# A change to a kernel

A Trainium2 kernel in raw Bass. Each change is traced through the code before it is run; then its result is given, and at the end why.

## The inputs

From the reference program:

~~~python
D_MODEL = 1024
BATCH = 1
SEQ = 1024
DEPTH = 1
PLE_DIM = 256
MLA_HEADS = 4
QK_NOPE_DIM = 128
QK_ROPE_DIM = 64
QK_HEAD_DIM = QK_NOPE_DIM + QK_ROPE_DIM
V_HEAD_DIM = 128
Q_LORA_RANK = 256
KV_LORA_RANK = 128
ROPE_THETA = 10000.0
MLA_WIDTH = MLA_HEADS * V_HEAD_DIM
Q_BLOCK = 128
MLSTM_HEADS = 4
MLSTM_HEAD_DIM = 128
MLSTM_WIDTH = MLSTM_HEADS * MLSTM_HEAD_DIM
CONV_WIDTH = 4
CHUNK = 64
D_MIX = MLA_WIDTH + MLSTM_WIDTH
IN_SIZES = (Q_LORA_RANK, KV_LORA_RANK, QK_ROPE_DIM, MLSTM_WIDTH, MLSTM_WIDTH, MLSTM_WIDTH, MLSTM_WIDTH, MLSTM_HEADS, MLSTM_HEADS)
D_IN = sum(IN_SIZES)
D_FF = ((8 * D_MODEL + 3 * 256 - 1) // (3 * 256)) * 256
EPS = 1e-6
N_MIXERS = 2
POOL_EXPAND = 2
D_POOL = POOL_EXPAND * D_MODEL
POOL_WINDOWS = (2, 4, 8, 16)
N_POOL_GROUPS = len(POOL_WINDOWS)
POOL_GROUP = D_POOL // N_POOL_GROUPS
HEAD_DIM = 64
N_HEADS = D_MODEL // HEAD_DIM
N_KV = 4
HPG = N_HEADS // N_KV
D_ATT = N_HEADS * HEAD_DIM
D_KV = N_KV * HEAD_DIM
N_BRANCH = 3
def setup_inputs(seed=0):
    out = dict(first_inputs(seed))
    for name, value in second_inputs(seed + 1).items():
        if name != "x":
            out[name + "_2"] = value
    return out
def setup_inputs(seed=0):
    import zlib
    import numpy as np
    out = dict(_drawn_inputs(seed))
    spreads = {}
    factors = {'q_norm': 5.979,
     'kv_norm': 3.629,
     'conv_b': 18.407,
     'gate_bias_i': 200.0,
     'ln_g_2': 21.896,
     'ln_b_2': 22.506,
     'pool_scale_2': 73.297,
     'mlstm_norm': 7.061}
    for name, (base, spread) in spreads.items():
        noise = np.random.default_rng([zlib.crc32(name.encode()), seed]).standard_normal(out[name].shape)
        drawn = base * np.exp(spread * noise) if base else spread * noise
        out[name] = __import__('jax').numpy.asarray(drawn.astype(out[name].dtype))
    for name, factor in factors.items():
        out[name] = (out[name] * factor).astype(out[name].dtype)
    return out
~~~

## The kernel

This version passes the check below. Parts that the changes do not touch are left out, as marked.

~~~python
from contextlib import ExitStack
import concourse.bass as bass
from concourse import mybir
F32 = mybir.dt.float32
F32R = mybir.dt.float32r
I32 = mybir.dt.int32
ACT = mybir.ActivationFunctionType
ALU = mybir.AluOpType
AX = mybir.AxisListType
P = 128
S = 1024
D = 1024
HALF = 512
TB = S // P
# ... lines 15 to 27 left out
MH_SCALE = 128.0 ** -0.5
# ... lines 29 to 57 left out
def build(nc, a, out):
    ctx = ExitStack()
    with ctx:
# ... lines 61 to 188 left out
        vo = at("vo", [P, TB, P + 1], O1)
# ... lines 190 to 192 left out
        e_buf, d_t, inter, s_t, q_in, k_w = (
            at(name, [P, 2, P], O2 + 544 + KB * j)
            for j, name in enumerate(("e_buf", "d_t", "inter", "s_t", "q_in", "k_w")))
# ... lines 196 to 274 left out
        ps = ctx.enter_context(nc.psum_tensor("ps", [P, 8, HALF], F32))
# ... lines 276 to 312 left out
        st_full, mk_full, e_ready, dt_ready, ib_ready, st_ready, mk_nat, kw_ready, qin_ready = map(sem, (
            "st_full", "mk_full", "e_ready", "dt_ready", "ib_ready", "st_ready", "mk_nat", "kw_ready", "qin_ready"))
        num_full, num_taken, cn_full, cn_done = map(sem, (
            "num_full", "num_taken", "cn_full", "cn_done"))
# ... lines 317 to 515 left out
        def sp_program(sp):
# ... lines 517 to 640 left out
            for h in range(HEADS - 1):
                sp.wait_ge(up_full, FULL_HEAD[h])
                head_weights(h + 1)
                sp.wait_ge(dt_ready, 8 * h + 8)
# ... lines 645 to 871 left out
        def pool_program(pool):
# ... lines 873 to 921 left out
            def chunk_exponents(h, i):
                if i == 0:
                    pool.wait_ge(head_g, 48 * h + 48)
                if i >= 2:
                    pool.wait_ge(dt_ready, 8 * h + i - 1)
                g.tensor_tensor(e_buf[:, i % 2, :], r_b[:, i * P:(i + 1) * P], causal_t[:], ALU.add).then_inc(e_ready, 1)
            def carried_queries(h, i):
                pool.wait_ge(ib_ready, 8 * h + i + 1)
                if i >= 2:
                    pool.wait_ge(num_full, 8 * h + i - 1)
                g.tensor_tensor(q_in[:, i % 2, :], m_queries(h)[:, i * P:(i + 1) * P], inter[:, i % 2, :],
                                ALU.mult).then_inc(qin_ready, 1)
# ... lines 934 to 1130 left out
        def pe_program(pe):
            mm, tr = nc.tensor.matmul, nc.tensor.transpose
# ... lines 1133 to 1135 left out
            def three(out_ap, terms, start=True, stop=True, onto=False):
                n = 3 * len(terms)
                j = 0
                for lh, ll, rh, rl in terms:
                    for l, r in ((lh, rh), (lh, rl), (ll, rh)):
                        last = mm(out_ap, l, r, start=(start and j == 0), stop=(stop and j == n - 1), skip_group_check=onto)
# ... lines 1142 to 1164 left out
            for _ in range(15):
                mm(ps[:, 0, 0:P], ones[:], ones[:], start=True, stop=True)
# ... lines 1167 to 1169 left out
            for _ in range(6):
                mm(ps[:, 0, 0:P], ones[:], ones[:], start=True, stop=True)
            QUARTER = S // 4
            def spread_columns(q):
# ... lines 1174 to 1177 left out
                mm(ps[:, SPREAD_BANK, 0:QUARTER], ones[:], spread[:, cs], start=True, stop=True).then_inc(gain_spread, 1)
            def first_terms(ks):
                for k in ks:
                    if k % 2 == 0:
                        pe.wait_ge(rows_split, k // 2 + 1)
                    for m in range(2):
                        w_h = wcols(0, k, m)[0]
                        mm(quarter_out(0, m), w_h, u_hi[:, k, 0:QUARTER], start=(k == 0), stop=False)
                        mm(quarter_out(0, m), w_h, u_lo[:, k, 0:QUARTER], start=False, stop=False)
            def first_low_terms(ks):
                for k in ks:
                    for m in range(2):
                        mm(quarter_out(0, m), wcols(0, k, m)[1], u_hi[:, k, 0:QUARTER], start=False, stop=(k == KD - 1))
            def in_quarter(q, spread_at=None):
                ts = slice(q * QUARTER, (q + 1) * QUARTER)
                for k in range(KD):
                    if k % 2 == 0:
                        pe.wait_ge(rows_split, 4 * q + k // 2 + 1)
                    for m in range(2):
                        w_h, w_l = wcols(0, k, m)
                        mm(quarter_out(q, m), w_h, u_hi[:, k, ts], start=(k == 0), stop=False)
                        mm(quarter_out(q, m), w_h, u_lo[:, k, ts], start=False, stop=False)
                        last = mm(quarter_out(q, m), w_l, u_hi[:, k, ts], start=False, stop=(k == KD - 1))
# ... lines 1201 to 1231 left out
            for j in range(4):
                cs = slice((j % 2) * HALF, (j % 2 + 1) * HALF)
                mm(ps[:, j, :], ones_r[:], sq_hi[:, j // 2, cs], start=True, stop=False)
                mm(ps[:, j, :], ones_r[:], sq_lo[:, j // 2, cs], start=False, stop=True).then_inc(in_full, 1)
# ... lines 1236 to 1277 left out
                        pe.wait_ge(up_taken, TAKEN_V[n])
                    latent_rows(ps[:, n, :], wqn_hi, wqn_lo, slice(0, NOPE), n).then_inc(up_full, 1)
            def up_rotary(pair, n, parts=(0, 1)):
                if 0 in parts:
                    pe.wait_ge(heads_split, SPLIT_HEAD[pair] if pair else 1)
                if pair == 0:
                    pe.wait_ge(c11_ready, IN_QUADS - 1)
                    pe.wait_ge(quad_summed, 4 * (IN_QUADS - 1))
                elif 0 in parts:
                    pe.wait_ge(probs_done, 8 * n + 7)
                else:
                    pe.wait_ge(st_ready, 8 * n + 8)
                for e in parts:
                    latent_rows(ps[:, turned_bank(pair, n, e), :], wqr_hi, wqr_lo, slice(P * e, P * e + P), n).then_inc(up_full, 1)
            def up_keys(h):
                for n in range(2):
                    if h == 0:
                        pe.wait_ge(up_taken, TAKEN_V[2 + n])
                    elif n == 0:
                        pe.wait_ge(num_taken, 8 * h)
                        pe.wait_ge(cn_done, 7 * h)
                    elif KEY_BANK[h][n] == 4:
                        pe.wait_ge(o_taken, 8 * h)
                    ts = slice(n * HALF, (n + 1) * HALF)
                    three(ps[:, KEY_BANK[h][n], :], [(wk_hi[:], wk_lo[:], c_kv_hi[:, ts], c_kv_lo[:, ts])]).then_inc(up_full, 1)
            def chunk_rows(h):
                if h == HEADS - 1:
                    pe.wait_ge(heads_split, LAST_ROWS)
                else:
                    pe.wait_ge(mqkv_ready, 1)
                pe.wait_ge(up_split, 4 * h + 2)
                for t in range(TB - 1):
                    last = tr(ps[:, t // 4, (t % 4) * P:(t % 4 + 1) * P], m_keys(h)[:, t * P:(t + 1) * P], ident[:])
                    if t in (3, TB - 2):
                        last.then_inc(mk_full, 1)
            def head_rows(h, banks):
                pe.wait_ge(hs_ready, h + 1)
                for t in range(TB):
                    last = tr(ps[:, banks[t // 4], (t % 4) * P:(t % 4 + 1) * P], h_nat[:, t, 0:P], ident[:])
                    if t % 4 == 3:
                        last.then_inc(ht_full, 1)
            def scores(h, s):
                i = Q_ORDER[s]
                blk, o = slice(i * P, (i + 1) * P), score_bank(i)
                if s >= 2 and h == HEADS - 1:
                    pe.wait_ge(p_ready, probs_scaled(h, s - 2))
                elif s >= 2:
                    pe.wait_ge(probs_done, 8 * h + s - 1)
                edge = HALF - o % HALF
                for c0, c1 in ((0, min(edge, (i + 1) * P)), (edge, (i + 1) * P)):
                    if c0 >= c1:
                        continue
                    cs = slice(c0, c1)
                    passes = ((q_n_hi[:, blk], k_n_hi[:, cs]), (q_n_hi[:, blk], k_n_lo[:, cs]), (q_n_lo[:, blk], k_n_hi[:, cs]),
                              (q_stack[:, blk], k_pe_hi[:, cs]), (q_stack[:, blk], k_pe_lo[h % 2][:, cs]))
                    for j, (q, k) in enumerate(passes):
                        last = mm(psf[:, o + c0:o + c1], q, k, start=(j == 0), stop=(j == 4))
                    if i == TB - 1 and c0 == 0 and h < HEADS - 1:
                        last.then_inc(s_half, 1)
                last.then_inc(s_full, 1)
            def probs_transposed(h, s):
                n = Q_ORDER[s] + 1
                pe.wait_ge(p_ready, probs_scaled(h, s) - s % 2)
                if s == 0:
                    pe.wait_ge(dve_head, h + 1)
                else:
                    pe.wait_ge(pt_taken, 8 * h + s)
                for j in range(n):
                    if s % 2 and j == n // 2:
                        pe.wait_ge(p_ready, probs_scaled(h, s))
                    last = tr(psf[:, 1024 + j * P:1024 + (j + 1) * P],
                              probs[:, s % 2, j * P:(j + 1) * P], ident[:])
                last.then_inc(pt_full, 1)
            def values(h, s):
                i = Q_ORDER[s]
                pe.wait_ge(pt_taken, 8 * h + s + 1)
                if s >= 1:
                    pe.wait_ge(o_taken, 8 * h + s)
                for j in range(i + 1):
                    last = mm(ps[:, 4, 0:P], v_rows(h, j), probs_t[:, j, :], start=(j == 0), stop=(j == i))
# ... lines 1358 to 1377 stand in the diff
                pe.wait_ge(up_split, 4 * h + 4)
                pe.wait_ge(qp_ready, TURN_LOW[h] - (h == HEADS - 1))
                if h in (1, 2):
                    pe.wait_ge(qp_ready, TURN_READ[1, h - 1])
                chunk_scores(h, 0)
                scores(h, 0)
                pe.wait_ge(mk_nat, 2 * h + 2)
                if h == HEADS - 1:
                    pe.wait_ge(up_taken, TAKEN_HEAD[h])
                    pe.wait_ge(qp_ready, TURN_LOW[h])
                for s in range(TB):
                    if s + 1 < TB:
                        scores(h, s + 1)
                    if 1 <= s < TB - 1:
                        values(h, s - 1)
                    if s == 0:
# ... lines 1394 to 1404 stand in the diff
            up_rotary(0, 1)
            all_values()
            up_queries(0)
            up_keys(0)
            chunk_rows(0)
            pe.wait_ge(kpe_split, US_ROWS + 2)
            for h in range(HEADS - 1):
                head_steps(h)
                if h < 2:
                    up_rotary(1, h, (1,))
                    probs_transposed(h, TB - 1)
                    up_queries(h + 1)
                    values(h, TB - 1)
                    up_keys(h + 1)
                else:
                    up_queries(h + 1)
                    probs_transposed(h, TB - 1)
                    up_keys(h + 1)
                    values(h, TB - 1)
                chunk_rows(h + 1)
                pe.wait_ge(pt_taken, 8 * h + 8)
                head_rows(h, (2, 3))
            head_steps(HEADS - 1)
            probs_transposed(HEADS - 1, TB - 1)
            def f_transposed(t):
                pe.wait_ge(rows_ready, 8 + t + 1)
                if t >= 2:
                    pe.wait_ge(rows_split, 16 + 2 * t - 2)
                for k in range(KD):
                    b = 4 + 2 * (t % 2) + k // 4
                    last = tr(ps[:, b, (k % 4) * P:(k % 4 + 1) * P], f_blk[:, k * P:(k + 1) * P], ident[:])
                    if k % 4 == 3:
                        last.then_inc(rows_full, 1)
            def mixed(t, e):
                pe.wait_ge(msplit_ready, msplit_at(t, e))
                for k in range(4 * e, 4 * e + 4):
                    s = slot_of[k // 2]
                    for n in range(2):
                        o, c = ps[:, 2 * (t % 2) + n, :], (k % 2) * 1024 + n * HALF
                        l_hi, l_lo = mix_hi[t % 2][:, k, :], mix_lo[t % 2][:, k, :]
                        mm(o, l_hi, w_hi[s][:, c:c + HALF], start=(k == 0), stop=False)
                        mm(o, l_hi, w_lo[s][:, c:c + HALF], start=False, stop=False)
                        last = mm(o, l_lo, w_hi[s][:, c:c + HALF], start=False, stop=(k == 7))
                        if k == 7:
                            last.then_inc(mix_full, 1)
                    if t == TB - 1 and k in (1, 3):
                        last.then_inc(mix_used, 1)
            tile_ready(T_OUT + 1)
            mixed(0, 0)
            values(HEADS - 1, TB - 1)
            head_rows(HEADS - 1, (5, 6))
            mixed(1, 0)
            tile_ready(T_OUT + 3)
            mixed(0, 1)
            mixed(1, 1)
            for t in range(2, TB):
                pe.wait_ge(mix_taken, t - 1)
                mixed(t, 0)
                if t == 2:
                    f_transposed(0)
                mixed(t, 1)
                f_transposed(t - 1)
            def gate_block(b, k0=0, k1=KD):
                c, n = b % 2, b // 2
                terms = []
                for k in range(k0, k1):
                    w_h, w_l = ring[2 * c + k // 4]
                    f_h, f_l = f_part[k // 4][n]
                    cs = slice((k % 4) * P, (k % 4 + 1) * P)
                    terms.append((w_h[:, cs], w_l[:, cs], f_h[:, k % 4, :], f_l[:, k % 4, :]))
                last = three(ps[:, b, :], terms, start=(k0 == 0), stop=(k1 == KD))
                if k1 == KD:
                    last.then_inc(std_full, 1)
            factors = (f_part[0][0], f_sum[1], f_sum[0], f_sum[2], f_part[1][0], f_part[1][1], f_sum[3])
            def quad(q, bank0, factors, order=ORDER, sums=None, at=0):
                for i, o in enumerate(order):
                    pe.wait_ge(w_split, IN_BLOCKS + blocks_split(q) + at + i + 1)
                    if sums:
                        sums(o)
                    if o >= 4:
# ... lines 1485 to 1648 left out
            for g in range(GROUPS):
# ... lines 1650 to 1652 left out
                for k in range(4):
                    pe.wait_ge(parted[k // 2], T_POOL + g + 1)
                    pe.wait_ge(pm_split, 4 * g + k + 1)
                    for m in range(4):
# ... lines 1657 to 1660 left out
                        mm(ps[:, m, :], w_hi[1][:, c:c + P], x_h, start=(k == 0), stop=False)
                        mm(ps[:, m, :], w_hi[1][:, c:c + P], x_l, start=False, stop=False)
                        last = mm(ps[:, m, :], w_lo[1][:, c:c + P], x_h, start=False, stop=(k == 3))
# ... lines 1664 to 1700 left out
        def act_program(act):
# ... lines 1702 to 1880 left out
            def copy_values(h):
                if h:
                    act.wait_ge(num_full, 8 * h)
                else:
                    act.wait_ge(v_in, 16)
                f(vo[:, :, 0:P], m_v[:, :, h * P:(h + 1) * P], ACT.Copy).then_inc(mqkv_ready, 1)
# ... lines 1887 to 1905 left out
            def take_chunk_rows(h):
                for j in range(2):
                    n = 4 - j
                    act.wait_ge(mk_full, 2 * h + j + 1)
                    f(k_nat[:, 4 * j:4 * j + n, :], ps[:, j, 0:n * P].rearrange("p (t n) -> p t n", t=n),
                      ACT.Copy, scale=MH_SCALE).then_inc(mk_nat, 1)
# ... lines 1912 to 1922 left out
            def chunk_weights(h, i):
# ... lines 1924 to 1926 left out
                f(d_t[:, i % 2, :], e_buf[:, i % 2, :], ACT.Exp, bias=u_col[:, i:i + 1]).then_inc(dt_ready, 1)
                f(inter[:, i % 2, :], r_b[:, i * P:(i + 1) * P], ACT.Exp, bias=m_prev[:, i:i + 1]).then_inc(ib_ready, 1)
            def row_squares(h, i):
                act.wait_ge(num_taken, 8 * h + i + 1)
                return f(sink[:], h_nat[:, i, 0:P], ACT.Square, accum_out=var8[:, i:i + 1])
            def head_steps(h):
                for s in range(TB):
                    w, i = s % 2, Q_ORDER[s]
                    if s < TB - 1:
                        act.wait_ge(dt_ready, 8 * h + s + 1)
# ... lines 1937 to 1940 left out
                        f(k_w[:, w, :], k_nat[:, s, :], ACT.Copy, scale=d_t[:, w, P - 1:P]).then_inc(kw_ready, 1)
# ... lines 1942 to 1977 left out
            for h in range(HEADS - 1):
# ... lines 1979 to 1983 left out
                if h == HEADS - 2:
# ... lines 1985 to 1993 left out
                    act.wait_ge(qin_ready, 7 * h + 7)
# ... lines 1995 to 2007 left out
                act.wait_ge(qin_ready, 7 * h + 7)
# ... lines 2009 to 2327 left out
        def dve_program(dve):
# ... lines 2329 to 2529 left out
                    dst = [mix[:, 6 + b % 2, half(b // 2)] for b in range(4)]
                if q:
                    iq_sums(q + 1)
                dve.wait_ge(prod_full, 7 * q + 2)
                dve.wait_ge(prod_copied, 3 * q + 1)
                if q:
                    dve.wait_ge(quad_summed, 4 * q)
                v.tensor_tensor(iq_copy[:, 3, :], iq_copy[:, 0, :], ps[:, b0 + 1, :], ALU.add).then_inc(quad_summed, 1)
                if convs:
                    conv(2 * q - 1)
                if q == IN_QUADS - 1:
                    latent_q_parts()
                dve.wait_ge(prod_copied, 3 * q + 3)
                own.do(dve, v.tensor_tensor(iq_copy[:, 1, :], iq_copy[:, 1, :], iq_copy[:, 2, :], ALU.add))
                dve.wait_ge(quad_summed, 4 * q + 1)
                if q == 0:
                    for t in (6, 7):
                        dve.wait_ge(rows_in[t], 32)
                elif convs:
                    dve.wait_ge(conv_done, 2 * q - 1)
                v.tensor_tensor(dst[3], iq_copy[:, 3, :], iq_copy[:, 1, :], ALU.add).then_inc(quad_summed, 1)
                if convs:
                    conv(2 * q - 2)
                    dve.wait_ge(conv_done, 2 * q)
                if q == IN_QUADS - 1:
                    latent_kv_parts()
                for j, b in enumerate((2, 1)):
                    dve.wait_ge(prod_full, 7 * q + 6 + j)
                    v.tensor_tensor(dst[b], iq_copy[:, 3, :], ps[:, b0 + 2 + j, :], ALU.add).then_inc(quad_summed, 1)
            dve.wait_ge(prod_full, IN_BLOCKS)
            v.memset(vo[:, :, P:P + 1], 1.0).then_inc(dve_head, 1)
            def turned_rows(pair, n):
                return q_turned[n if pair == 0 else 0][:]
            def turn_queries(pair, n):
                if pair:
                    dve.wait_ge(qp_ready, TURN_READ[pair, n] - 1)
                dve.wait_ge(up_full, FULL_TURN[pair, n])
                own.mark(v.scalar_tensor_tensor(q_pe[:, half(n)], ps[:, turned_bank(pair, n, 0), :], QK_SCALE, rot[:, half(n)],
                                                ALU.mult, ALU.mult))
                v.scalar_tensor_tensor(turned_rows(pair, n), ps[:, turned_bank(pair, n, 1), :], QK_SCALE, rot_swapped[:, half(n)],
                                       ALU.mult, ALU.mult).then_inc(qp_ready, 1)
            def sum_turned(pair, n):
                own.wait(dve)
                dve.wait_ge(qp_ready, TURN_READ[pair, n])
                v.tensor_tensor(q_pe[:, half(n)], q_pe[:, half(n)], turned_rows(pair, n), ALU.add).then_inc(qp_ready, 1)
            def turned_low(h, n):
                here, there = (PAIR_B, PAIR_A) if h % 2 else (PAIR_A, PAIR_B)
                dve.wait_ge(up_taken, TAKEN_TURN[h][n])
                v.tensor_tensor(q_stack[there, half(n)], q_pe[here, half(n)], q_stack[here, half(n)].bitcast(F32),
                                ALU.subtract).then_inc(qp_ready, 1)
            def split_query(h, n):
                dve.wait_ge(up_taken, TAKEN_Q[h] + n + 1)
                v.scalar_tensor_tensor(q_n_lo[:, half(n)], ps[:, n, :], QK_SCALE, q_n_hi[:, half(n)].bitcast(F32),
                                       ALU.mult, ALU.subtract).then_inc(up_split, 1)
            def split_keys(h):
                for n in range(2):
                    dve.wait_ge(up_taken, TAKEN_K[h] + n + 1)
                    v.tensor_tensor(k_n_lo[:, half(n)], ps[:, KEY_BANK[h][n], :], k_n_hi[:, half(n)].bitcast(F32),
                                    ALU.subtract).then_inc(up_split, 1)
            def split_mix(t, e):
                k, rows = slice(4 * e, 4 * e + 4), mix[:, :, t * P:(t + 1) * P]
                if t >= 2 and e == 0:
                    dve.wait_ge(mix_full, 2 * t - 2)
                own.do(dve, v.tensor_copy(mix_hi[t % 2][:, k, :], rows[:, k, :]))
                v.tensor_tensor(mix_lo[t % 2][:, k, :], rows[:, k, :], mix_hi[t % 2][:, k, :].bitcast(F32),
                                ALU.subtract).then_inc(msplit_ready, 1)
            def mask_block(i):
                block = psf[:, score_bank(i) + i * P:score_bank(i) + (i + 1) * P]
                own.do(dve, v.tensor_tensor(block, block, causal_r[:].bitcast(F32), ALU.add))
            def row_maxima(h, s):
                i = Q_ORDER[s]
                o = score_bank(i)
                if i == TB - 1 and h < HEADS - 1:
                    dve.wait_ge(s_half, h + 1)
                    own.mark(v.tensor_reduce(half_max[:, 0:1], psf[:, o:o + HALF], AX.X, ALU.max, negate=True))
                    dve.wait_ge(s_full, 8 * h + s + 1)
                    mask_block(i)
                    own.do(dve, v.tensor_reduce(half_max[:, 1:2], psf[:, o + HALF:o + (i + 1) * P], AX.X, ALU.max, negate=True))
                    v.tensor_tensor(neg_max[:, i:i + 1], half_max[:, 0:1], half_max[:, 1:2], ALU.min).then_inc(nm_ready, 1)
                    return
# ... lines 2610 to 2615 stand in the diff
                    wide = (i + 1) * P
                    if s == 0:
# ... lines 2618 to 2628 stand in the diff
                    if late:
                        src, o = psf, score_bank(i)
                        if s >= 2:
                            dve.wait_ge(pt_full, 8 * h + s - 1)
                    first = (i + 1) // 2 * P if s % 2 else 0
                    if first:
                        v.tensor_scalar(probs[:, w, 0:first], src[:, o:o + first], row_inv[:, i:i + 1], None,
                                        ALU.mult).then_inc(p_ready, 1)
                    v.tensor_scalar(probs[:, w, first:wide], src[:, o + first:o + wide], row_inv[:, i:i + 1], None,
# ... lines 2638 to 2643 stand in the diff
                        dve.wait_ge(num_full, 8 * h + TB)
                    v.tensor_copy(h_nat[:, s, :], ps[:, 7, 0:P + 1]).then_inc(num_taken, 1)
                    if s == 0:
                        v.tensor_copy(state[:], ps[:, 7, 2 * P:3 * P + 1]).then_inc(cn_done, 1)
                    elif s < TB - 1:
                        dve.wait_ge(cn_done, 7 * h + s)
                        v.scalar_tensor_tensor(state[:], state[:], inter[:, w, P - 1:P], ps[:, 7, 2 * P:3 * P + 1],
                                               ALU.mult, ALU.add).then_inc(cn_done, 1)
                    if late and s in (1, 3):
                        if s == 1:
                            dve.wait_ge(o_taken, 8 * h + 1)
                            dve.wait_ge(mqkv_ready, HEADS + 1)
                            own.mark(v.tensor_copy(mix_hi[0][:, 0:4, :], mix[:, 0:4, 0:P]))
                        else:
                            own.wait(dve)
                            v.tensor_tensor(mix_lo[0][:, 0:4, :], mix[:, 0:4, 0:P], mix_hi[0][:, 0:4, :].bitcast(F32),
                                            ALU.subtract).then_inc(msplit_ready, 1)
            def head_sums(h, late=False):
                dve.wait_ge(num_taken, 8 * h + 8)
                dve.wait_ge(heads_in, 32)
                own.do(dve, v.scalar_tensor_tensor(den, h_nat[:, :, P], -1.0, h_nat[:, :, P], ALU.mult, ALU.max))
                own.do(dve, v.tensor_tensor(den, den, floor_col[:, TB * h:TB * h + TB], ALU.max))
                own.do(dve, v.reciprocal(den_inv, den))
                dve.wait_ge(hsq_ready, h + 1)
                own.do(dve, v.tensor_tensor(var8, var8, den_inv, ALU.mult))
                v.tensor_tensor(var8, var8, den_inv, ALU.mult).then_inc(hvar_ready, 1)
                if late:
                    dve.wait_ge(o_taken, 8 * h + Q_ORDER.index(1) + 1)
                    split_mix(1, 0)
            def norm_head(h):
                dve.wait_ge(act_head, h + 2)
                own.do(dve, v.reciprocal(rs8, sd8))
                own.do(dve, v.tensor_tensor(h_scale, rs8, den_inv, ALU.mult))
                scale = h_scale.rearrange("p (t n) -> p t n", n=1).to_broadcast([P, TB, P])
                v.tensor_tensor(h_nat[:, :, 0:P], h_nat[:, :, 0:P], scale, ALU.mult).then_inc(hs_ready, 1)
            def gate_head(h, banks=(2, 3)):
                dve.wait_ge(in_taken, 25)
                for n in range(2):
                    dve.wait_ge(ht_full, 2 * h + n + 1)
                    rows = mix[:, HEADS + h, half(n)]
                    ins = v.scalar_tensor_tensor(rows, ps[:, banks[n], :], head_gain[:, h:h + 1], rows, ALU.mult, ALU.mult)
                    if n == 0:
                        own.mark(ins)
                    else:
                        ins.then_inc(dve_head, 1)
            dve.wait_ge(early_act, 9)
            turn_queries(0, 0)
            turn_queries(0, 1)
            sum_turned(0, 0)
            sum_turned(0, 1)
            turned_low(0, 0)
            turned_low(0, 1)
            split_query(0, 0)
            split_query(0, 1)
            split_keys(0)
            for h in range(HEADS - 1):
                head_steps(h)
                head_sums(h)
                turned_low(h + 1, 0)
                if h == 0:
                    turned_low(h + 1, 1)
                if h < HEADS - 2:
                    turn_queries(1, h)
                    if h == 1:
                        sum_turned(1, 1)
                    norm_head(h)
                    split_query(h + 1, 0)
                    split_query(h + 1, 1)
                    if h == 1:
                        turned_low(2, 1)
                    else:
                        sum_turned(1, 0)
                    split_keys(h + 1)
                else:
                    split_query(h + 1, 0)
                    norm_head(h)
                    split_query(h + 1, 1)
                    split_keys(h + 1)
                    turned_low(h + 1, 1)
            head_steps(HEADS - 1, late=True)
# ... lines 2724 to 3263 left out
~~~

## The check

Each version is built for the chip and then run in the instruction-level simulator with its race detector on. The run must end, and the outputs must be finite and agree with the reference within bounds. A version can fail by a data race, a semaphore race, a deadlock, NaN or inf, wrong values, a read of memory that it has not written, or a refusal by the build. The simulator fills memory that was never written with NaN and refuses most reads of bytes that still belong to an earlier tile.

## Change 1, to the kernel above

~~~diff
--- before.py
+++ after.py
@@ -1358,20 +1358,21 @@
                 last.then_inc(o_full, 1)
             def chunk_scores(h, i):
                 blk = slice(i * P, (i + 1) * P)
+                if i:
+                    pe.wait_ge(st_ready, 8 * h + i)
                 mm(ps[:, 5, 0:P], m_keys(h)[:, blk], m_queries(h)[:, blk], start=True, stop=True).then_inc(st_full, 1)
             def chunk_state(h, i):
                 pe.wait_ge(st_ready, 8 * h + i + 1)
-                if i < TB - 1:
-                    pe.wait_ge(kw_ready, 7 * h + i + 1)
+                if i >= 1:
+                    pe.wait_ge(num_taken, 8 * h + i)
+                last = mm(ps[:, 7, 0:P + 1], s_t[:, i % 2, :], vo[:, i, :], start=True, stop=(i == 0))
                 if i >= 1:
                     pe.wait_ge(qin_ready, 7 * h + i)
-                    pe.wait_ge(num_taken, 8 * h + i)
                     pe.wait_ge(cn_done, 7 * h + i)
-                last = mm(ps[:, 7, 0:P + 1], s_t[:, i % 2, :], vo[:, i, :], start=True, stop=(i == 0))
-                if i >= 1:
                     last = mm(ps[:, 7, 0:P + 1], q_in[:, i % 2, :], state[:], start=False, stop=True)
                 last.then_inc(num_full, 1)
                 if i < TB - 1:
+                    pe.wait_ge(kw_ready, 7 * h + i + 1)
                     mm(ps[:, 7, 2 * P:3 * P + 1], k_w[:, i % 2, :], vo[:, i, :], start=True, stop=True).then_inc(cn_full, 1)
             def head_steps(h):
                 pe.wait_ge(up_taken, TAKEN_HEAD[h] - (h == HEADS - 1))
@@ -1394,11 +1395,12 @@
                         pe.wait_ge(mqkv_ready, 2 + h)
                     if s == TB - 1 and h < 2:
                         up_rotary(1, h, (0,))
+                    if s + 1 < TB:
+                        chunk_scores(h, s + 1)
                     chunk_state(h, s)
                     if s == TB - 1:
                         values(h, s - 1)
                     if s + 1 < TB:
-                        chunk_scores(h, s + 1)
                         probs_transposed(h, s)
             pe.wait_ge(latent_split, 1)
             up_rotary(0, 0)
@@ -2610,6 +2612,13 @@
                 dve.wait_ge(s_full, 8 * h + s + 1)
                 mask_block(i)
                 v.tensor_reduce(neg_max[:, i:i + 1], psf[:, o:o + (i + 1) * P], AX.X, ALU.max, negate=True).then_inc(nm_ready, 1)
+            def chunk_weighted(h, s):
+                dve.wait_ge(st_full, 8 * h + s + 1)
+                dve.wait_ge(dt_ready, 8 * h + s + 1)
+                if s >= 2:
+                    dve.wait_ge(num_full, 8 * h + s - 1)
+                v.scalar_tensor_tensor(s_t[:, s % 2, :], ps[:, 5, 0:P], MH_SCALE, d_t[:, s % 2, :],
+                                       ALU.mult, ALU.mult).then_inc(st_ready, 1)
             def head_steps(h, late=False):
                 for s in range(TB):
                     w, i = s % 2, Q_ORDER[s]
@@ -2618,11 +2627,7 @@
                         if h:
                             gate_head(h - 1)
                         row_maxima(h, 0)
-                    dve.wait_ge(st_full, 8 * h + s + 1)
-                    dve.wait_ge(dt_ready, 8 * h + s + 1)
-                    if s >= 2:
-                        dve.wait_ge(num_full, 8 * h + s - 1)
-                    v.scalar_tensor_tensor(s_t[:, w, :], ps[:, 5, 0:P], MH_SCALE, d_t[:, w, :], ALU.mult, ALU.mult).then_inc(st_ready, 1)
+                        chunk_weighted(h, 0)
                     dve.wait_ge(probs_done, 8 * h + s + 1)
                     own.do(dve, v.reciprocal(row_inv[:, i:i + 1], row_sum[:, i:i + 1]))
                     src, o = probs[:, w, :], 0
@@ -2638,6 +2643,7 @@
                                     ALU.mult).then_inc(p_ready, 1)
                     if s + 1 < TB:
                         row_maxima(h, s + 1)
+                        chunk_weighted(h, s + 1)
                     if s < TB - 1:
                         dve.wait_ge(cn_full, 7 * h + s + 1)
                     else:
~~~

### Trace

1. Hunks in order.
 - PE `chunk_scores`: adds `pe.wait_ge(st_ready, 8 * h + i)` for i ≥ 1, before a matmul into bank 5, columns 0:128.
 - PE `chunk_state`: keeps `st_ready` and `num_taken` ahead of the `s_t` matmul into bank 7, columns 0:129. It moves `qin_ready` and `cn_done` behind that matmul and `kw_ready` behind the numerator, ahead of the matmul into bank 7, columns 256:385.
 - PE `head_steps`: `chunk_scores(h, s + 1)` moves from after `chunk_state(h, s)` to before it.
 - DVE: new `chunk_weighted(h, s)` holds the old waits and the `s_t` write. It runs for chunk 0 after `row_maxima(h, 0)`, and for chunk s+1 after `row_maxima(h, s + 1)`, that is before the bank 7 reads of step s.

2. Bank 5: can `chunk_scores(h, s + 1)` overwrite scores that DVE has not read? For i=1 the new wait is st_ready ≥ 8h+1, met by `chunk_weighted(h, 0)`. For i=4 it is 8h+4, after chunk 3; for i=7 it is 8h+7, after chunk 6. Each count means that the preceding read of `ps[:, 5, 0:P]` has completed. For i=0 there is no wait, as before; `head_steps` still begins with its other waits, and the final chunk of a head is read before `num_full` 8h+8. In head 1, chunk 0 comes after `up_keys(1)`, whose `num_taken` ≥ 8 implies that. The added wait closes the bank.

3. Can the DVE and PE queues block each other? At s=0 DVE issues `row_maxima(h, 1)`, then `chunk_weighted(h, 1)` needs st_full 8h+2. PE at s=0 does `scores(h, 1)`, then `chunk_scores(h, 1)` needing st_ready 8h+1, which chunk 0 already gave. PE then runs `chunk_state(h, 0)`, and DVE may wait for cn_full 7h+1.
 At s=3 DVE needs st_full 8h+5 and num_full 8h+3. PE gives the first in its step 3 before `chunk_state(h, 3)`, and the second in step 2. PE needs num_taken 8h+3 and cn_done 7h+3, both from DVE step 2.
 At s=6, chunk 7 needs st_full 8h+8 from PE step 6 and num_full 8h+6 from PE step 5. At s=7 no further chunk is weighted; DVE waits for num_full 8h+8. The printed PE–DVE waits contain no cycle.

4. Does the earlier `dt_ready` need make a cycle through ACT or Pool? DVE step s now waits for dt_ready 8h+s+2 before its num_taken 8h+s+1. Pool's `chunk_exponents(h, s + 1)` needs only dt_ready 8h+s, which is earlier. ACT's `row_squares` would block it only if called for step s ahead of `chunk_weights(h, s + 1)`; that call order and the waits at 1924-1926 are left out, so no finding is placed there.

5. Is `s_t` still double buffered safely? Chunk s writes slot s%2. At s=2 the wait is num_full 8h+1, set by the last matmul of chunk state 0, which read slot 0. At s=7 it is 8h+6, for chunk state 5 in slot 1. At the next head's chunk 0 and 1, DVE has already passed its final num_full wait of the preceding head. The operands are one PSUM input and one SBUF input, the same instruction as before, so the rule on one PSUM tensor input is kept.

6. `q_in` and `k_w` after the moved waits: the matmul reading `q_in[:, i % 2, :]` still follows qin_ready 7h+i, with values 7h+1, 7h+4 and 7h+7 for i=1, 4, 7. Its completion gives num_full, which is what `carried_queries` waits for at i ≥ 2. `state[:]` is read after cn_done 7h+i, so the value written in DVE step i-1 is present. The `k_w` matmul follows kw_ready 7h+i+1. These SBUF reads have their producers.

7. Accumulation in bank 7: the first matmul has start=True, then for i ≥ 1 the second adds with start=False, and only afterwards does the 256:385 matmul start. No other group opens between the two numerator terms. The Trainium skill's PSUM page says that a start clears bits and not data, so older data at 256:385 survives the new start. The accumulated values are not upset by the early start.

8. That leaves the access itself: what now keeps PE out of bank 7 while DVE reads 256:385? DVE step s does, after cn_full 7h+s+1:
 - `v.tensor_copy(h_nat[:, s, :], ps[:, 7, 0:P + 1]).then_inc(num_taken, 1)`
 - then `v.tensor_copy(state[:], ps[:, 7, 2 * P:3 * P + 1])` at s=0, or the `scalar_tensor_tensor` reading the same columns at s=1..6, each with `then_inc(cn_done, 1)`.
 PE for h=0, i=1 waits for st_ready ≥ 2 and num_taken ≥ 1, then issues the `s_t` matmul into `ps[:, 7, 0:P + 1]`. num_taken becomes 1 when the first copy completes; the second read of bank 7 comes after it. The `cn_done` ≥ 1 wait, which would cover that second read, stands after the matmul.

9. Can another earlier wait supply that order? In the old order st_ready 8h+i+1 came in DVE step i, behind the state update of step i-1; now `chunk_weighted(h, 1)` increments it in step 0, before both bank 7 reads. `scores(h, 2)` waits for probs_done 8h+1 or a p_ready count of step 0, neither of which is past the state copy. `chunk_scores(h, 1)` was issued in PE step 0. In PE step 1, `chunk_scores(h, 2)` waits for st_ready 8h+2, again from DVE step 0 before the reads. `values(h, 0)` waits for pt_taken and at s ≥ 1 for o_taken, whose producers are not the state copy in any printed line.
 A middle trip agrees: i=4 waits for num_taken 8h+4 and st_ready 8h+5, while cn_done 7h+4 comes from the DVE instruction after num_taken 8h+4. At i=7 the same holds between num_taken 8h+7 and cn_done 7h+7. No printed wait before the first matmul supplies the order.

10. Do disjoint columns make it harmless? Bank 7 is 512 fp32 columns, so 0:129 and 256:385 are the same 2 KiB bank, and both accesses span all four partition quadrants. The Trainium skill's PSUM page states that a TensorE write and a VectorE read in one bank and quadrant at once collide even at disjoint columns, and that hardware does not arbitrate. It says to guard by bank × quadrant, not by address. The old DVE wait on cn_full before even the `h_nat` copy kept the two engines apart on this bank. The unordered pair is a PSUM bank conflict, first possible at h=0, i=1.

11. Weighing: the bank 5 reuse, slots and printed wait cycle close. The state read of step i-1 and the first numerator matmul of chunk i have no order, in every head and for i=1..7. The forecast is that the race detector reports this conflict in the first head; finite values should otherwise be right, since the start alters no data at 256:385. Doubt remains only in the left-out ACT waits.

Verdict before the run: it fails with a data race (chance of passing: 22 in 100).

### Result

The version failed with a data race.

~~~text
PsumBankConflict: PSUM bank conflict (core 0): PE WRITE(ps) and the earlier DVE READ(ps) both use PSUM bank 7, partitions 0-31, and nothing orders them: the earlier instruction is DVE instruction #235 and engine PE is only synchronized with DVE instructions through #234.
Prior Instruction I-15349 : DVE TensorCopy out=[dt.float32@state_175_set:[[129, 128], [1, 129]]] in=[dt.float32@ps_set+3840:[[4096, 128], [1, 129]]]  update:S[cn_done]++1
Current Instruction I-3952 :  PE Matmult wait:S[num_taken]>=1 out=[dt.float32@ps_set+3584:[[4096, 128], [1, 129]]] in=[dt.float32@vo_173_set+129:[[1032, 128], [1, 129]], dt.float32@s_t_179_set+128:[[256, 128], [1, 128]]] start_tensor_calc=True stop_tensor_calc=False tile_size=(128, 128) tile_position=(0, 0) 
~~~

## Trying a fix

Steps 8 and 9 found this fault: DVE #235 is the `state` copy from bank 7, and PE's `s_t` matmul holds only `num_taken` ≥ 1, which stops at #234. The repair has to put `cn_done` ≥ 7h+i ahead of that matmul; `qin_ready` can stay behind it.

~~~diff
--- before.py
+++ after.py
@@ -1366,8 +1366,8 @@
                 if i >= 1:
                     pe.wait_ge(num_taken, 8 * h + i)
+                    pe.wait_ge(cn_done, 7 * h + i)
                 last = mm(ps[:, 7, 0:P + 1], s_t[:, i % 2, :], vo[:, i, :], start=True, stop=(i == 0))
                 if i >= 1:
                     pe.wait_ge(qin_ready, 7 * h + i)
-                    pe.wait_ge(cn_done, 7 * h + i)
                     last = mm(ps[:, 7, 0:P + 1], q_in[:, i % 2, :], state[:], start=False, stop=True)
                 last.then_inc(num_full, 1)
~~~

For i=1..7 the count 7h+i comes from DVE step i-1, after its last bank 7 read, so the matmul follows both reads. That step needs `st_full` 8h+i+1 and `cn_full` 7h+i, both given in PE step i-1, so the wait adds no printed cycle. The remaining risk is a hidden fault: `st_ready` now comes earlier, and the left-out ACT waits at 1924-1926 may have leaned on its old place for slot reuse of `inter`. Chance of passing: 73 in 100.

The patched version passed the check.

The run confirms that `cn_done` ahead of the `s_t` matmul cures the race; no second fault showed in the simulator, and the patched version was not run on a chip. The patch gives up only the overlap of that matmul with the preceding state update. `qin_ready`, `kw_ready` and the earlier chunk scores keep their new places. The forecast's doubt about `inter` rested on left-out ACT lines, and the check reported nothing there. No other printed place needs the same repair.

## Why change 1 failed

The deciding rule, in the message and in the Trainium skill's PSUM page, is that two engines must be ordered by bank and quadrant, disjoint columns included. Before the change, `pe.wait_ge(cn_done, 7 * h + i)` stood before the numerator's first matmul, and `st_ready` 8h+i+1 also came only after the state update. By that page an overlap on a chip raises `PSUM_COLLISION` (status 1004) and mostly corrupts the read; not run.

The trace in hindsight. The forecast before the change was right: steps 8, 9 and the bank rule in step 10 decided it, and the message confirms h=0, i=1.

Step 10 is false where it says that the DVE wait on `cn_full` "kept the two engines apart on this bank". That wait still stands in the failing version; the `cn_done` wait before the numerator matmul had ordered this pair.

Step 5 is also wrong in one phrase: `num_full` 8h+1 is not set by "the last matmul of chunk state 0". The last matmul there reads `k_w` and raises `cn_full`; the numerator matmul before it, which reads `s_t` slot 0, raises `num_full`, so the slot finding stands.

Step 4 left the order of `row_squares` open on left-out lines. The patched version keeps the reordered chunk scores and the moved `chunk_weighted`, so in the simulator the left-out ACT order brought no deadlock.

To carry over. When a wait is moved behind the first matmul of a group, check every other engine's access to that PSUM bank in the quadrants the matmul writes, not just the columns it writes. A count raised by the first of two reads does not cover the second.
